# A change to a kernel

A Trainium2 kernel in raw Bass. Each change is traced through the code before it is run; then its result is given, and at the end why.

## The inputs

From the reference program:

~~~python
D_MODEL = 2048
BATCH = 1
SEQ = 256
DEPTH = 1
GRID_W = 64
CTX_LEN = 256
EPS = 1e-6
RWKV_HEADS = 16
RWKV_HEAD = 64
RWKV_DIM = RWKV_HEADS * RWKV_HEAD
DECAY_LORA = 96
AAA_LORA = 96
GATE_LORA = 256
N_DIR = 2
DECAY_SCALE = math.exp(-0.5)
LNX_EPS = 64e-5
MLA_HEADS = 16
Q_LORA = 512
KV_LORA = 512
QK_NOPE = 128
QK_ROPE = 64
V_HEAD = 128
ROPE_THETA = 10000.0
ATTN_SCALE = (QK_NOPE + QK_ROPE) ** -0.5
Q_BLOCK = 128
D_FF = 5632
CONV_W = 3
N_BRANCH = 2
RWKV_IN = 3 * RWKV_DIM + N_DIR * DECAY_LORA + N_DIR * AAA_LORA + GATE_LORA
MLA_IN = Q_LORA + KV_LORA + QK_ROPE
GATE_IN = N_BRANCH * D_MODEL
D_IN = RWKV_IN + MLA_IN + GATE_IN
RWKV_SPLITS = [RWKV_DIM, 2 * RWKV_DIM, 3 * RWKV_DIM,
               3 * RWKV_DIM + N_DIR * DECAY_LORA,
               3 * RWKV_DIM + N_DIR * (DECAY_LORA + AAA_LORA)]
DEPTH_2 = 2
D_MIX = D_MODEL
SSD_WIDTH = D_MIX // 2
SSD_HEAD_DIM = 64
SSD_HEADS = SSD_WIDTH // SSD_HEAD_DIM
SSD_GROUPS = 2
SSD_STATE = 128
SSD_CONV = 4
def setup_inputs(seed=0):
    out = dict(first_inputs(seed))
    for name, value in second_inputs(seed + 1).items():
        if name != "x":
            out[name + "_2"] = value
    return out
def setup_inputs(seed=0):
    import zlib
    import numpy as np
    out = dict(_drawn_inputs(seed))
    spreads = {}
    factors = {'norm_mix_pre': 4.386,
     'norm_mix_post': 7.419,
     'norm_ffn_pre': 6.316,
     'norm_ffn_post': 8.0,
     'rwkv_k_k': 6.653,
     'rwkv_k_a': 5.606,
     'rwkv_lnx_w': 8.0,
     'rwkv_lnx_b': 7.663,
     'mla_q_norm': 8.0,
     'mla_kv_norm': 8.0,
     'gate_b': 8.0,
     'ffn_conv_b': 8.0,
     'norm_w_2': 3.899,
     'ssd_conv_b_2': 4.838,
     'ssd_norm_w_2': 6.78,
     'cfm_conv_b_2': 8.0,
     'cfm_ln_w_2': 8.0,
     'cfm_ln_b_2': 8.0,
     'att_q_norm_w_2': 8.0,
     'att_k_norm_w_2': 8.0,
     'att_lambda_q1_2': 8.0,
     'att_lambda_k1_2': 8.0,
     'att_lambda_q2_2': 5.026,
     'att_lambda_k2_2': 3.764,
     'att_subln_w_2': 8.0,
     'ssd_d_2': 64.0}
    for name, (base, spread) in spreads.items():
        noise = np.random.default_rng([zlib.crc32(name.encode()), seed]).standard_normal(out[name].shape)
        drawn = base * np.exp(spread * noise) if base else spread * noise
        out[name] = __import__('jax').numpy.asarray(drawn.astype(out[name].dtype))
    for name, factor in factors.items():
        out[name] = (out[name] * factor).astype(out[name].dtype)
    return out
~~~

## The kernel

This version passes the check below. Parts that the changes do not touch are left out, as marked.

~~~python
import math
from contextlib import ExitStack, contextmanager
import numpy as np
import concourse.bass as bass
from concourse import mybir
F32 = mybir.dt.float32
ACT = mybir.ActivationFunctionType
ALU = mybir.AluOpType
AX = mybir.AxisListType.X
P = 128
T = 256
D = 2048
DC = D // P
EPS = 1e-6
R_DIM, R_HEADS, R_HEAD = 1024, 16, 64
RC = R_DIM // P
DLORA, GLORA = 96, 256
DECAY_SCALE = math.exp(-0.5)
# ... lines 19 to 72 left out
def _pack_front(a):
# ... lines 74 to 78 left out
    first = _tiles(w[:, R_DIM:R_DIM + 512])
# ... lines 80 to 112 left out
def _pack_columns_2(a, l):
# ... lines 114 to 125 left out
    for n, _ in COLS_2:
        if n == 'lam':
            cols.append(lam)
        elif n == 'dt_b':
            cols.append(wide(a['ssd_dt_bias_2'][l]))
        elif n == 'a_log':
            cols.append(wide(a['ssd_a_log_2'][l]))
        else:
# ... lines 134 to 140 stand in the diff
    i = np.arange(P)
    c = {}
    c['ident'] = np.eye(P)
    c['ones'] = np.ones((P, P))
    c['halves'] = (i[:, None] // 64 == i[None, :] // 64).astype(float)
# ... lines 146 to 154 left out
    t = np.arange(T)
    f = (np.float32(10000.0) ** (-np.arange(0, 32, 2, dtype=np.float32) / np.float32(32))).astype(np.float32)
# ... lines 157 to 160 left out
    f2 = (1.0 / (np.float32(10000.0) ** (np.arange(0, 64, 2, dtype=np.float32) / np.float32(64)))).astype(np.float32)
    ang = t[None, :].astype(np.float32) * f2[i % 32][:, None]
    c['cos_att'], c['sin_att'] = np.cos(ang), np.sin(ang)
    c['upto'] = np.stack([(i[:, None] + P * s <= t[None, :]).astype(float) for s in range(2)], 1)
    fwd = np.stack([i[:, None] < i[None, :], i[:, None] <= i[None, :]], 1)
# ... lines 166 to 172 stand in the diff
    future = np.where(i[:, None] >= i[None, :], 0.0, -1e30)
    c['future3'] = np.concatenate([future, np.zeros((P, P)), future], 1)
    return np.concatenate([np.asarray(c[n], np.float32).reshape(P, -1) for n, _ in CONSTS], 1)
class Line:
    def __init__(self, sem):
# ... lines 178 to 197 left out
        before = {}
# ... lines 199 to 210 left out
def build_program(nc, A, out):
    ctx = ExitStack()
    with ctx:
# ... lines 214 to 220 left out
        arena = ctx.enter_context(nc.sbuf_tensor("arena", [P, ARENA], F32))
        ps = ctx.enter_context(nc.psum_tensor("ps", [P, 8, 512], F32))
        A = {**A, **{k: nc.dram_tensor(k, [P, DC * T], F32, kind="Internal").ap() for k in ("keep_h", "keep_o")},
             'keep_v': nc.dram_tensor("keep_v", [P, RC * T], F32, kind="Internal").ap(),
             **{k: nc.dram_tensor(k, [64, 1024], F32, kind="Internal").ap() for k in ("pack", "pack_y", "pack_t")}}
        V, S, G, M = nc.vector, nc.scalar, nc.gpsimd, nc.tensor
        def line(name):
            return Line(ctx.enter_context(nc.semaphore(name)))
        def view(off, *dims):
            n = int(np.prod(dims))
            assert off + n <= ARENA, (off, dims)
            v = arena[:, off:off + n]
            if len(dims) == 1:
                return v
            names = "abcde"[:len(dims)]
            return v.rearrange(f"p ({' '.join(names)}) -> p {' '.join(names)}",
                               **{x: d for x, d in zip(names, dims)})
        def C(name, *dims):
            at, n = CON[name]
            v = con[:, at:at + n]
            if len(dims) < 2:
                return v
            names = "abcde"[:len(dims)]
            return v.rearrange(f"p ({' '.join(names)}) -> p {' '.join(names)}",
                               **{x: d for x, d in zip(names, dims)})
# ... lines 246 to 252 left out
        dve_step, act_step, pool_step = line("dve_step"), line("act_step"), line("pool_step")
# ... lines 254 to 260 left out
        def stream_weights(sp):
            def load(n, s):
                sp.dma_start(ring[:, s].rearrange("p k n -> p (k n)"),
                                               A['weights'][n, :, :] if isinstance(n, int) else
                                               A['weights'][bass.ds(n, 1), :, :].rearrange("a p n -> p (a n)"))\
                    .then_inc(filled[s].sem, filled[s].up(sp, 16))
            def loads(first, n):
                with turns(sp, n // SLOTS, {slot_left: SLOTS, **{f: 16 for f in filled}}) as i:
                    for s in range(SLOTS):
                        sp.wait_ge(slot_left.sem, slot_left.due(sp))
# ... lines 271 to 273 left out
            sp.wait_ge(slot_left.sem, slot_left.due(sp))
            for n in range(SLOTS, ADA_TILES):
                sp.wait_ge(slot_left.sem, slot_left.due(sp))
# ... lines 277 to 331 left out
        def rms(X, chunks, width, feats, sq, rstd, bank=0):
            step = max(1, chunks // 4)
            def act(a, squares=True, root=True):
                for c in range(0, chunks if squares else 0, step):
                    S.activation(sq[:, c:c + step], X[:, c:c + step], ACT.Square).then_inc(squared.sem, squared.up(a))
# ... lines 337 to 457 left out
        def front_act(a):
# ... lines 459 to 463 left out
            def row(g):
                a.wait_ge(row_mm.sem, g + 1)
                S.copy(rows[:, g % 2], ps[:, 7, :]).then_inc(row_ready.sem, 1)
# ... lines 467 to 483 left out
        def front_dve(v):
# ... lines 485 to 495 left out
            def scale(j):
# ... lines 497 to 523 left out
        def shift(eng, step, X, parts, segs, mu, tmp):
# ... lines 525 to 528 left out
            E.tensor_tensor(tmp[:, :, 1:T - 1], X[:, :, 0:T - 2], X[:, :, 2:T], ALU.add)\
                .then_inc(step.sem, step.up(eng))
            E.tensor_copy(tmp[:, :, 0:1], X[:, :, 1:2]).then_inc(step.sem, step.up(eng))
            E.tensor_copy(tmp[:, :, T - 1:T], X[:, :, T - 2:T - 1]).then_inc(step.sem, step.up(eng))
            eng.wait_ge(step.sem, step.now(eng))
            E.tensor_scalar(tmp, tmp, 0.5, None, ALU.mult).then_inc(step.sem, step.up(eng))
            eng.wait_ge(step.sem, step.now(eng))
            E.tensor_tensor(tmp, tmp, X, ALU.subtract).then_inc(step.sem, step.up(eng))
            eng.wait_ge(step.sem, step.now(eng))
            t2 = tmp.rearrange("p (c s) t -> p c (s t)", s=n)
            E.tensor_tensor(t2, t2, mu.unsqueeze(2).to_broadcast([parts, mu.shape[1], n * T]), ALU.mult)\
                .then_inc(step.sem, step.up(eng))
            eng.wait_ge(step.sem, step.now(eng))
            E.tensor_tensor(X, X, tmp, ALU.add).then_inc(step.sem, step.up(eng))
            eng.wait_ge(step.sem, step.now(eng))
# ... lines 544 to 558 left out
        def late_sums(v, first, last):
            for n in range(first, last):
                s, b, kt = n % LATE_SLOTS, n // 4, n % 4
                v.wait_ge(late_in[s].sem, late_in[s].due(v, 16))
                for k in range(WK):
                    c = csil[:, kt * WK + k, 1:2]
                    if kt == 0 and k == 0:
                        ins = V.tensor_scalar(part[:, b], late[:, s, k], c, None, ALU.mult)
                    else:
                        v.wait_ge(late_summed.sem, late_summed.now(v))
                        ins = V.scalar_tensor_tensor(part[:, b], late[:, s, k], c, part[:, b], ALU.mult, ALU.add)
                    ins.then_inc(late_summed.sem, late_summed.up(v))
# ... lines 571 to 593 left out
        def win_act(a):
            def evict(dst, src):
                a.wait_ge(win.full[0].sem, win.full[0].due(a))
                S.copy(dst, src).then_inc(win.free[0].sem, win.free[0].up(a))
# ... lines 598 to 607 left out
            S.copy(cq[:], ps[:, 0:4, 0:T]).then_inc(act_step.sem, act_step.up(a))
# ... lines 609 to 673 left out
        def latents_dve(v):
# ... lines 675 to 682 left out
            V.tensor_tensor(kr, ps[:, 2, 0:T], C('sin_mla'), ALU.mult).then_inc(dve_step.sem, dve_step.up(v))
# ... lines 684 to 711 left out
        def mla_pe(p):
            slot_of = {}
            def unit(g, u):
# ... lines 715 to 726 left out
                first = u in ("qr", "qn0", "kn0", "v0")
# ... lines 728 to 826 left out
        def mla_act(a):
            rw_loads(a)
            def unit_copy(g, u):
                a.wait_ge(unit_mm.sem, unit_made(g, u))
                S.copy(unit_into(g, u), ps[:, unit_bank(u), :]).then_inc(unit_act.sem, 1)
            def exps(g, h):
                b0 = score_banks(g, h)
                a.wait_ge(s_max.sem, 4 * g + h + 1)
                for qt in range(2):
                    ins = S.activation(pr[:, h % 2, qt], ps[:, b0 + qt, :], ACT.Exp,
                                       bias=mx[:, h % 2, 2 + qt:3 + qt], scale=ATTN_SCALE,
                                       accum_out=mx[:, h % 2, 4 + qt:5 + qt])
                ins.then_inc(s_exp.sem, 1)
# ... lines 840 to 924 left out
        HF = 4
        JOBS = 8
        y_acc, k_acc = view(0, RC, T), view(2048, RC, T)
        upw = view(4096, 2, 2, R_DIM)
        RB = 20992
        scratch = ring[:].rearrange("p s k n -> p (s k n)")
        AR = scratch[:, 0:4096].rearrange("p (b c l t) -> p b c l t", b=2, c=HF, l=2)
        PX = scratch[:, 4096:8192].rearrange("p (b x h t) -> p b x h t", b=2, x=2, h=8)
        BT, KT, tC = view(RB, 2, HF, T), view(RB + 2048, 2, HF, T), view(RB + 4096, HF, T)
        tok = view(RB + 5120, 2, 2, 512)
        MR = view(RB + 7168, 2, 8, 2, P)
        TR = view(RB + 11264, 2, 8, P)
        Gv = view(RB + 13312, 2, 512)
        U0, U = view(RB + 14336, 2, 512), view(RB + 15360, 2, 512)
# ... lines 939 to 945 stand in the diff
        fm, fr = view(RB + 21760, 2, 2, HF), view(RB + 21776, 2, 2, HF)
        ksq = view(RB + 7168, RC, 2 * T)
        kk_of = [view(0, RC, T), kv[:, 0:RC, 0:T]]
        one_less = small[:, 0:RC]
        L = {n: line(f"rw_{n}") for n in (
            "w_mm a_mm tri_mm p_mm t_mm mr_mm tr_mm g_mm z5_mm x5_mm z6_mm fin_mm u0_mm u_mm s_mm sr_mm y_mm "
            "sig_in a_in dec_in kd_in ab_ready kt_ready r_ready p_in pk_out pk_in subst yt_in y_out unpacked "
            "tok_in mr_in tr_in g_in z5_in x5_in z6_in fin_in zero5 zero6 u0_in u_in s_in sr_in y_in "
            "v_mm v_in sq_in ss_mm root_in inv_in kkb_mm kk_in ones_in").split()}
        ev = {n: x.sem for n, x in L.items()}
# ... lines 956 to 960 left out
        def direction(n, x):
            return x if n // 2 % 2 == 0 else 1 - x
# ... lines 963 to 980 left out
        def rw_sp(sp):
            scr, scr_y, scr_t = A['pack'], A['pack_y'], A['pack_t']
            blocks = lambda m, x, b: m[x * 32 + b * 8:x * 32 + b * 8 + 8, :].rearrange("h (r s) -> r h s", r=32)
            for n in range(JOBS):
                px = PX[:, n % 2]
                sp.wait_ge(ev['p_in'], 2 * n + 2)
                for x in range(2):
                    for b in range(4):
                        o = 32 * b
                        sp.dma_start(blocks(scr, x, b), px[o:o + 32, x, :, o:o + 32]).then_inc(ev['pk_out'], 16)
# ... lines 991 to 1003 stand in the diff
                    for b in range(d, 3 + d):
                        o, at = 32 * b, 32 * (b % 2)
                        sp.dma_start(Yx[o:o + 32, x, :, at:at + 32], blocks(other, x, b)).then_inc(ev['unpacked'], 16)
            sp.wait_ge(ring_free.sem, 1)
        def rw_pe(p):
            vtok = lambda n, x, h: kv[:, RC + n % 2 * HF + h % 4,
                                      n // 4 * T + x * P + h // 4 * 64:n // 4 * T + x * P + h // 4 * 64 + 64]
            def values():
                p.wait_ge(rw_zero.sem, 3)
                for g in range(8):
# ... lines 1014 to 1016 left out
                    for c in range(2):
                        for t in range(2):
                            at = g // 4 * T + t * P
                            mm = M.transpose(ps[:, bank, (2 * c + t) * P:(2 * c + t + 1) * P],
                                             kv[:, RC + g % 4 * 2 + c, at:at + P], C('ident'))
                    mm.then_inc(ev['v_mm'], 1)
            def key_sums():
                for c in range(RC):
                    p.wait_ge(ev['sq_in'], c + 1)
                    mm = M.matmul(ps[64:80, 0, :], C('heads')[:, c * 16:(c + 1) * 16], ksq[:, c],
# ... lines 1027 to 1034 left out
            def decay_loras(n):
                s, hf, q, i, b = job(n)
                for x in range(2):
                    at = q * T + x * P
                    mm = M.matmul(ps[:, x, :], wa[0:DLORA + 1, direction(n, x), at:at + P],
                                  upw[0:DLORA + 1, 0, direction(n, x), hf * 512:hf * 512 + 512], start=True, stop=True)
                mm.then_inc(ev['w_mm'], 1)
            def rate_loras(n):
                s, hf, q, i, b = job(n)
                for c in range(HF):
                    for x in range(2):
                        at, d, f = q * T + x * P, direction(n, x), (hf * HF + c) * P
                        mm = M.matmul(ps[:, 2 + c // 2, c % 2 * T + x * P:c % 2 * T + x * P + P],
                                      upw[0:DLORA + 1, 1, d, f:f + P], wa[0:DLORA + 1, 2 + d, at:at + P],
                                      start=True, stop=True)
                mm.then_inc(ev['a_mm'], 1)
            def cumulate(n):
                p.wait_ge(ev['sig_in'], n + 1)
# ... lines 1053 to 1061 stand in the diff
                p.wait_ge(ev['ab_ready'], n + 1)
                for x in range(2):
                    t = slice(x * P, x * P + P)
                    for c in range(HF):
                        for e in (0, 64):
                            rows, lane = BT[e:e + 64, b, c, t], AR[e:e + 64, b, c, 0, t]
                            lhs, rhs = (rows, lane) if direction(n, x) == 0 else (lane, rows)
                            mm = M.matmul(ps[:, 4 + 2 * x + e // 64, c * P:(c + 1) * P], lhs, rhs, start=True, stop=True)
                    mm.then_inc(ev['p_mm'], 1)
            def turn_over(n):
                p.wait_ge(ev['p_in'], 2 * n + 2)
                p.wait_ge(ev['kt_ready'], n + 1)
                for k, src in enumerate((BT, KT)):
# ... lines 1075 to 1078 left out
                    for x in range(2):
                        for c in range(HF):
                            mm = M.transpose(ps[:, 6 - 2 * k + x, c * P:(c + 1) * P],
                                             src[:, n % 2, c, x * P:x * P + P], C('ident'))
                        mm.then_inc(ev['t_mm'], 1)
            def key_products(n):
                b, emit = n % 2, n >= 4
                if n == 0:
                    p.wait_ge(ev['kk_in'], 1)
                if 1 <= n <= 6:
                    p.wait_ge(ev['s_in'], 2 * n)
                if n - 1 >= 4:
                    p.wait_ge(ev['y_in'], 2 * (n - 1 - 4) + 2)
# ... lines 1092 to 1125 left out
            def key_values(n):
                emit = n >= 4
                for x in range(2):
                    p.wait_ge(ev['mr_in'], mr_count(n, 4 if emit else x + 1))
# ... lines 1130 to 1134 left out
            def merge_32_first(n):
                p.wait_ge(ev['p_in'], min(2 * n + 4, 2 * JOBS))
# ... lines 1137 to 1182 left out
            def state_values(n, x):
# ... lines 1184 to 1189 left out
                for c in range(HF):
                    for e in (0, 64):
                        mm = M.matmul(ps[:, 2 * x + e // 64, c * 64:(c + 1) * 64], AR[e:e + 64, b, c, 0, t],
                                      st[e:e + 64, hf * HF + c], start=True, stop=True)
                mm.then_inc(ev['u0_mm'], 1)
            def state_reads(n, x):
# ... lines 1196 to 1198 left out
                if n + 1 < JOBS:
# ... lines 1200 to 1202 left out
                t, st = slice(x * P, x * P + P), St[:, direction(n, x)]
                for c in range(HF):
                    for e in (0, 64):
                        mm = M.matmul(ps[e:e + 64, 4 + x, c * P:(c + 1) * P], st[e:e + 64, hf * HF + c],
                                      AR[e:e + 64, b, c, 1, t], start=True, stop=True)
                mm.then_inc(ev['sr_mm'], 1)
            def chain(n):
                s, hf, q, i, b = job(n)
                emit = q == 1
# ... lines 1212 to 1214 left out
                for x in range(2):
                    p.wait_ge(ev['u0_in'], 2 * n + x + 1)
                    for h in range(8):
                        o = slice(h * 64, (h + 1) * 64)
                        mm = M.matmul(ps[:, 6 + x, o], px[:, x, h], U0[:, x, o], start=True, stop=True)
# ... lines 1220 to 1225 stand in the diff
                            o = ps[64 * e:64 * e + 64, x, c * 64:(c + 1) * 64]
                            M.matmul(o, tok[:, 1, x, at], vtok(n, x, h), start=True, stop=False)
# ... lines 1228 to 1233 stand in the diff
                                h = 4 * e + c
                                o = ps[64 * e:64 * e + 64, 2 + x, c * P:(c + 1) * P]
                                M.matmul(o, vtok(n, x, h), MR[:, x, h, 1], start=True, stop=False)
# ... lines 1237 to 1247 stand in the diff
            key_sums()
            p.wait_ge(ev['root_in'], 1)
            p.wait_ge(ev['v_in'], 8)
            p.wait_ge(ev['ones_in'], 1)
            loras(0)
            cumulate(0)
            p.wait_ge(ev['a_in'], 1)
            key_norms(0, 0)
            p.wait_ge(ev['dec_in'], 1)
            own_products(0)
            for n in range(JOBS):
                more = n + 1 < JOBS
                if n == 3:
                    key_norms(1, 2)
# ... lines 1262 to 1269 stand in the diff
                key_products(n)
                if n >= 4:
                    rate_products(n)
                if more:
                    p.wait_ge(ev['dec_in'], n + 2)
# ... lines 1275 to 1277 left out
                    own_products(n + 1)
                state_values(n, 0)
                state_reads(n, 0)
                merge_32_first(n)
# ... lines 1282 to 1287 stand in the diff
        def rw_act(a):
            def key_squares():
                for c in range(RC):
# ... lines 1291 to 1318 stand in the diff
                a.wait_ge(ev['a_in'], n + 1)
                for c in range(HF):
                    f = hf * HF + c
                    ins = S.activation(KT[:, b, c], BT[:, b, c], ACT.Identity, scale=K('k_a', f),
                                       bias=one_less[:, f:f + 1])
                ins.then_inc(ev['kd_in'], 1)
            def turned(n):
                for k in range(2):
                    for x in range(2):
                        a.wait_ge(ev['t_mm'], 4 * n + 2 * k + x + 1)
                        S.copy(tok[:, k, x], ps[:, 6 - 2 * k + x, :]).then_inc(ev['tok_in'], 1)
            def key_values(n):
                for x in range(2):
                    a.wait_ge(ev['g_mm'], 2 * n + x + 1)
# ... lines 1333 to 1339 stand in the diff
                a.wait_ge(ev['z5_mm'], n + 1)
                w5 = ps[:, 6, :].rearrange("p (x h t) -> p x h t", x=2, h=8)
                S.copy(W5[32:64], w5[32:64])
                S.copy(W5[96:128], w5[96:128]).then_inc(ev['z5_in'], 1)
                a.wait_ge(ev['x5_mm'], n + 1)
                x5 = ps[:, 7, :].rearrange("p (x h t) -> p x h t", x=2, h=8)
                for x in range(2):
                    if direction(n, x) == 0:
                        S.copy(px[0:32, x, :, 32:64], x5[0:32, x])
                        S.copy(Yx[32:64, x, :, 0:32], x5[32:64, x])
                        ins = S.copy(px[64:96, x, :, 96:128], x5[64:96, x])
                    else:
                        S.copy(px[32:64, x, :, 0:32], x5[32:64, x])
                        S.copy(Yx[64:96, x, :, 32:64], x5[64:96, x])
                        ins = S.copy(px[96:128, x, :, 64:96], x5[96:128, x])
                ins.then_inc(ev['x5_in'], 1)
                reads_copy(n, 1)
                for x in range(2):
                    a.wait_ge(ev['z6_mm'], 2 * n + x + 1)
                    S.copy(W6[64:128, x], ps[64:128, 6 + x, :].rearrange("p (h t) -> p h t", h=8))\
                        .then_inc(ev['z6_in'], 1)
                for x in range(2):
                    a.wait_ge(ev['fin_mm'], 2 * n + x + 1)
                    src = ps[:, 6 + x, :].rearrange("p (h t) -> p h t", h=8)
                    if direction(n, x) == 0:
                        ins = S.copy(px[0:64, x, :, 64:128], src[0:64])
                    else:
                        ins = S.copy(px[64:128, x, :, 0:64], src[64:128])
                    ins.then_inc(ev['fin_in'], 1)
            def reads_copy(n, x):
                s, hf, q, i, b = job(n)
                if q == 1 and i == 0:
                    a.wait_ge(ev['sr_mm'], 2 * (n - 4) + x + 1)
                    S.copy(y_acc[:, hf * HF:hf * HF + HF, x * P:(x + 1) * P],
# ... lines 1374 to 1390 stand in the diff
                    key_rates(n + 1)
                key_values(n)
                merges(n)
                chain(n)
        def rw_pool(g):
            def reads(n):
                s, hf, q, i, b = job(n)
                g.wait_ge(ev['dec_in'], n + 1)
                G.tensor_tensor(AR[:, b, :, 1], AR[:, b, :, 1], rr[:, hf * HF:hf * HF + HF], ALU.mult)\
                    .then_inc(ev['r_ready'], 1)
                g.wait_ge(ev['r_ready'], n - 3)
            def clear(n):
                px = PX[:, n % 2]
                x = 0 if direction(n, 0) == 1 else 1
# ... lines 1405 to 1414 left out
            for n in range(-1, JOBS):
                if n + 2 < JOBS and n + 2 >= 4:
                    reads(n + 2)
                if n + 1 < JOBS:
                    clear(n + 1)
        def rw_dve(v):
            def step(ins):
                ins.then_inc(dve_step.sem, dve_step.up(v))
                v.wait_ge(dve_step.sem, dve_step.now(v))
# ... lines 1424 to 1435 left out
            def own_keys(q, b0):
                v.wait_ge(ev['kkb_mm'], q + 1)
                for c in range(RC):
                    ins = V.scalar_tensor_tensor(kk_of[q][:, c], kv[:, c, q * T:(q + 1) * T], K('k_k', c),
                                                 ps[:, b0 + c // 2, c % 2 * T:(c % 2 + 1) * T], ALU.mult, ALU.mult)
                ins.then_inc(ev['kk_in'], 1)
                v.wait_ge(ev['kk_in'], q + 1)
            def own_factors(n):
# ... lines 1444 to 1451 left out
                V.tensor_tensor(bt, bt, tC, ALU.mult).then_inc(ev['ab_ready'], 1)
            def key_factors(n):
# ... lines 1454 to 1456 left out
                if q == 0:
                    step(V.tensor_tensor(kt, kt, k, ALU.mult))
                    V.tensor_tensor(kt, kt, tC, ALU.mult).then_inc(dve_step.sem, dve_step.up(v))
                elif i == 0:
                    step(V.tensor_tensor(k_acc[:, f], kt, k, ALU.mult))
                    V.tensor_tensor(kt, k_acc[:, f], tC, ALU.mult).then_inc(dve_step.sem, dve_step.up(v))
                else:
                    step(V.tensor_tensor(kt, kt, k, ALU.mult))
                    step(V.tensor_tensor(k_acc[:, f], k_acc[:, f], kt, ALU.add))
                    V.tensor_tensor(kt, kt, tC, ALU.mult).then_inc(dve_step.sem, dve_step.up(v))
# ... lines 1467 to 1473 left out
            def own_products(n):
                for x in range(2):
                    v.wait_ge(ev['p_mm'], 2 * n + x + 1)
                    V.tensor_tensor(PX[:, n % 2, x], ps[:, 4 + 2 * x:6 + 2 * x, :].rearrange("p b (c t) -> p (b c) t", c=4),
                                    over(C('causal', 2, 2, P)[:, 0, 0], 8, P), ALU.mult).then_inc(ev['p_in'], 1)
            def key_products(n):
                emit = n >= 4
                mask = C('causal', 2, 2 * P)
                for x in range(2):
                    d = direction(n, x)
                    if not emit:
# ... lines 1485 to 1494 left out
            def rate_masks(n):
                mask = C('causal', 2, 2 * P)
                for x in range(2 if n >= 4 else 0):
                    v.wait_ge(ev['tr_mm'], 2 * (n - 4) + x + 1)
                    V.tensor_tensor(TR[:, x], ps[:, 2 * x:2 * x + 2, :].rearrange("p b (c t) -> p (b c) t", c=4),
                                    over(mask[:, direction(n, x), P:2 * P], 8, P), ALU.mult).then_inc(ev['tr_in'], 1)
# ... lines 1501 to 1516 stand in the diff
                        ins.then_inc(ev['subst'], 1)
            def first_values(n):
                for x in range(2):
                    v.wait_ge(ev['u0_mm'], 2 * n + x + 1)
                    if x == 0:
                        v.wait_ge(ev['g_in'], 2 * n + 2)
                    V.tensor_tensor(U0[:, x].rearrange("p (b t) -> p b t", b=2), ps[:, 2 * x:2 * x + 2, 0:256],
                                    Gv[:, x].rearrange("p (b t) -> p b t", b=2), ALU.add).then_inc(ev['u0_in'], 1)
            def states(n):
                s, hf, q, i, b = job(n)
                for x in range(2):
                    st = St[:, direction(n, x), hf * HF:hf * HF + HF]
                    v.wait_ge(ev['s_mm'], 2 * n + x + 1)
                    step(V.tensor_tensor(st, st, ps[:, x, 0:256].rearrange("p (c t) -> p c t", c=HF), ALU.add))
                    V.tensor_tensor(st, st, spread(fr[:, b, x], HF, 64), ALU.mult).then_inc(ev['s_in'], 1)
                v.wait_ge(ev['s_in'], 2 * n + 2)
            def outputs(n):
                s, hf, q, i, b = job(n)
                for x in range(2):
                    y = y_acc[:, hf * HF:hf * HF + HF, x * P:(x + 1) * P]
                    bank = lambda k: ps[:, k, :].rearrange("p (c t) -> p c t", c=HF)
# ... lines 1538 to 1542 left out
                    V.tensor_tensor(y, y, bank(2 + x), ALU.add).then_inc(ev['y_in'], 1)
                v.wait_ge(ev['y_in'], 2 * (n - 4) + 2)
# ... lines 1545 to 1617 left out
        def post_dve(v):
# ... lines 1619 to 1636 left out
            for c in range(RC):
                ins = V.tensor_scalar(yc[:, c], yc[:, c], K('lnx_w', c), K('lnx_b', c), ALU.mult, ALU.add)
                ins.then_inc(dve_step.sem, dve_step.up(v))
# ... lines 1640 to 1669 left out
        def drain(eng, copy, half, n_turns, dst):
# ... lines 1671 to 1687 left out
        def merge_act(a):
# ... lines 1689 to 1691 left out
            drain(a, S.copy, 0, 2, yb)
            drain(a, S.copy, 0, 2, yb[:, DC:])
# ... lines 1694 to 1696 left out
            with turns(a, 4, {**bg.per(), gate_in: 2, gate_used: 2}) as i:
                for h in range(2):
                    a.wait_ge(bg.full[h].sem, bg.full[h].due(a))
                    a.wait_ge(gate_used.sem, gate_used.due(a))
                    for s in range(4):
                        ins = S.activation(gt[:, h, s], ps[:, 4 * h + s, 0:T], ACT.Sigmoid,
                                           bias=K('gate_b', 0, 2 * DC)[:, bass.ds(i * 8 + (4 * h + s), 1)])
                        if s == 3:
                            ins.then_inc(gate_in.sem, gate_in.up(a))
# ... lines 1706 to 1733 left out
        def wait(eng, name, n=1):
# ... lines 1735 to 1739 left out
        def out_pe(p, ktiles, moving, before, second=None, squares=4):
# ... lines 1741 to 1798 left out
        def wout_act(a):
# ... lines 1800 to 1802 left out
            for k in range(DC):
                ins = S.activation(hs[:, k, 0:T], xT[:, k], ACT.Copy, scale=cx2[:, k:k + 1])
            ins.then_inc(nb["xs"].sem, nb["xs"].up(a))
# ... lines 1806 to 1845 left out
        def ffn_act(a):
# ... lines 1847 to 1849 left out
            with turns(a, FB, {conv_ready: 1, gelu_ready: 1}) as i:
                a.wait_ge(conv_ready.sem, conv_ready.due(a))
                for s in range(4):
                    ins = S.activation(ge[:, s], cv[:, s], ACT.Gelu_apprx_tanh,
                                       bias=K('conv_b', 0, FC)[:, bass.ds(i * 4 + s, 1)])
                ins.then_inc(gelu_ready.sem, gelu_ready.up(a))
# ... lines 1856 to 1937 left out
        def norm2_act(a, l):
# ... lines 1939 to 1941 left out
            for g in range(4):
                wait(a, "scaled")
                for c in range(4 * g, 4 * g + 4):
                    ins = S.activation(hB[:, c], hB[:, c], ACT.Copy, scale=K2(l, 'norm', c))
                ins.then_inc(nb["hb"].sem, nb["hb"].up(a))
# ... lines 1947 to 1960 left out
        def mix_pe(p, l):
            block = lambda n, extra=None: column_block(p, mb, n % 2, 4, lambda kc: hB[:, kc, :], extra=extra)
            second = lambda bank: ps[:, bank, T:2 * T]
            def cumulative():
                p.wait_ge(N['z_in'].sem, N['z_in'].due(p))
                p.wait_ge(N['a_in'].sem, N['a_in'].due(p))
# ... lines 1967 to 1972 left out
            def sums(bank, src):
# ... lines 1974 to 2023 left out
        def mix_act(a, l):
# ... lines 2025 to 2027 left out
            def drain_block(half, dst, extra=()):
# ... lines 2029 to 2031 left out
                S.copy(dst, ps[:, 4 * half:4 * half + 4, 0:T]).then_inc(act_step.sem, act_step.up(a))
# ... lines 2033 to 2044 left out
            S.activation(adt[:], adt[:], ACT.Exp, scale=-1.0).then_inc(act_step.sem, act_step.up(a))
            a.wait_ge(act_step.sem, act_step.now(a))
            S.activation(ea, K2(l, 'a_log', 0, 16), ACT.Exp).then_inc(N['ea'].sem, N['ea'].up(a))
# ... lines 2048 to 2078 left out
            S.copy(vT[:], ps[:, 2:4, :]).then_inc(act_step.sem, act_step.up(a))
# ... lines 2080 to 2082 left out
        def cfm_taps(eng, step, E, l, chunks):
            for c in chunks:
                E.tensor_scalar(cc[:, c], cu[:, c], K2(l, 'c_conv_w', 4 * (CFM_K - 1) + c),
                                               K2(l, 'c_conv_b', c), ALU.mult, ALU.add)\
                    .then_inc(step.sem, step.up(eng))
                eng.wait_ge(step.sem, step.now(eng))
            for j in range(1, CFM_K):
                for c in chunks:
                    if E is G:
                        E.tensor_scalar(ctap[:, j:T], cu[:, c, 0:T - j],
                                                       K2(l, 'c_conv_w', 4 * (CFM_K - 1 - j) + c), None, ALU.mult)\
                            .then_inc(step.sem, step.up(eng))
                        eng.wait_ge(step.sem, step.now(eng))
                        E.tensor_tensor(cc[:, c, j:T], cc[:, c, j:T], ctap[:, j:T], ALU.add)\
                            .then_inc(step.sem, step.up(eng))
                        eng.wait_ge(step.sem, step.now(eng))
                        continue
                    E.scalar_tensor_tensor(cc[:, c, j:T], cu[:, c, 0:T - j],
                                                          K2(l, 'c_conv_w', 4 * (CFM_K - 1 - j) + c), cc[:, c, j:T],
                                                          ALU.mult, ALU.add)\
                        .then_inc(step.sem, step.up(eng))
                    eng.wait_ge(step.sem, step.now(eng))
# ... lines 2105 to 2111 left out
        def mix_dve(v, l):
# ... lines 2113 to 2131 left out
            V.scalar_tensor_tensor(av[:], dtv[:], -1.0, over(ea, 2, S_HEADS), ALU.mult, ALU.mult)\
                .then_inc(N['a_in'].sem, N['a_in'].up(v))
            v.wait_ge(N['a_in'].sem, N['a_in'].now(v))
# ... lines 2135 to 2137 left out
            for n, c in enumerate(XORD):
# ... lines 2139 to 2145 left out
                for j in range(1, 4):
                    ins = V.scalar_tensor_tensor(dst[:, j:T], src[:, 0:T - j], K2(l, 's_conv_w', 12 * (3 - j) + c),
                                                 dst[:, j:T], ALU.mult, ALU.add)
                    ready = N['conv'] if j == 3 else dve_step
                    ins.then_inc(ready.sem, ready.up(v))
# ... lines 2151 to 2176 left out
            for half in range(2):
# ... lines 2178 to 2180 left out
                V.tensor_tensor(m, m, over(C('sin_att'), 4, T), ALU.mult).then_inc(dve_step.sem, dve_step.up(v))
                V.tensor_tensor(x, x, over(C('cos_att'), 4, T), ALU.mult).then_inc(dve_step.sem, dve_step.up(v))
# ... lines 2183 to 2196 left out
                V.tensor_tensor(cbm[:, g, 0:T], ps[:, 4 + g, 0:T], C('upto', 2, T)[:, 0], ALU.mult)\
                    .then_inc(dve_step.sem, dve_step.up(v))
                V.tensor_tensor(cbm[:, g, T:T + P], ps[:, 4 + g, T:T + P], C('upto', 2, T)[:, 1, P:T], ALU.mult)\
# ... lines 2200 to 2203 left out
        def ssd_pe(p):
            def sums(h):
# ... lines 2206 to 2226 left out
        def ssd_act(a):
            for h in range(S_HEADS):
                a.wait_ge(N['diff'].sem, N['diff'].due(a))
                S.activation(dd[:, h % 2], dd[:, h % 2], ACT.Exp).then_inc(N['dec'].sem, N['dec'].up(a))
            a.wait_ge(N['y_out'].sem, N['y_out'].due(a))
            rms_s[1](a, root=False)
        def ssd_dve(v, l):
# ... lines 2234 to 2266 left out
            v.sem_inc(N['y_out'].sem, N['y_out'].up(v))
# ... lines 2268 to 2270 left out
        def att_pe(p):
# ... lines 2272 to 2295 left out
            p.wait_ge(N['y_out'].sem, N['y_out'].due(p))
# ... lines 2297 to 2320 left out
        def att_act(a):
            def exps(h):
                a.wait_ge(at['s_max'].sem, at['s_max'].due(a))
                b = h % 2
                for c in range(2):
                    for qt, (lo, hi) in enumerate(((0, P), (P, P + T))):
                        n = 2 * c + qt
                        ins = S.activation(sa[:, b, c, lo:hi], sa[:, b, c, lo:hi], ACT.Exp,
                                           bias=small[:, 16 * b + 4 + n:16 * b + 5 + n], scale=1.0 / 8,
                                           accum_out=small[:, 16 * b + 8 + n:16 * b + 9 + n])
                ins.then_inc(at['s_exp'].sem, at['s_exp'].up(a))
            def turn(h):
                a.wait_ge(at['t_mm'].sem, at['t_mm'].due(a))
                S.copy(wT[:, h % 2], ps[:, 4 + h % 2, 0:384]).then_inc(at['t_in'].sem, at['t_in'].up(a))
# ... lines 2335 to 2345 left out
        def att_dve(v, l):
# ... lines 2347 to 2371 left out
            def mix(h):
# ... lines 2373 to 2380 left out
                for qt, (lo, hi) in enumerate(((0, P), (P, P + T))):
# ... lines 2382 to 2385 left out
                    ins = V.scalar_tensor_tensor(wt[:, b, lo:hi], sa[:, b, 0, lo:hi], r[:, qt:qt + 1],
                                                 sa[:, b, 1, lo:hi], ALU.mult, ALU.subtract)
                    ready = at['w_in'] if qt else dve_step
                    ins.then_inc(ready.sem, ready.up(v))
# ... lines 2390 to 2529 left out
def _inputs(a):
    a = {k: np.asarray(v) for k, v in a.items()}
    fm = lambda x: x.reshape(T, DC, P).transpose(2, 1, 0).reshape(P, DC * T)
# ... lines 2533 to 2558 left out
~~~

## The check

Each version is built for the chip and then run in the instruction-level simulator with its race detector on. The run must end, and the outputs must be finite and agree with the reference within bounds. A version can fail by a data race, a semaphore race, a deadlock, NaN or inf, wrong values, a read of memory that it has not written, or a refusal by the build. The simulator fills memory that was never written with NaN and refuses most reads of bytes that still belong to an earlier tile. The race detector takes semaphore waits and drains, with what follows from them, as order. Queue order serves between TensorE's matmuls and transposes, except in the row-tile case below; on another engine it does not order a compute instruction's write after an earlier compute instruction's read, whatever the distance. It also counts as data races, when nothing orders them, two engines on one PSUM bank and 32-partition quadrant, reads included; two matmuls from different row tiles of one tiling mode into one bank and quadrant; and two Pool instructions in which different Q7 cores both read or both write the same 16 partitions, the cores being counted from each operand's start partition. A wait on an engine's compute instruction covers its earlier compute instructions. Most reads of SBUF or PSUM bytes last written under another tensor's name are refused, padding included.

## Change 1, to the kernel above

~~~diff
--- before.py
+++ after.py
@@ -134,7 +134,7 @@
             cols.append(_columns(np.asarray(parts[n]).reshape(-1)))
     return np.concatenate(cols, 1)
 CONSTS = [('ident', P), ('ones', P), ('halves', P), ('rot_mla', P), ('rot_att', P), ('cos_mla', T), ('sin_mla', T),
-          ('cos_att', T), ('sin_att', T), ('upto', 2 * T), ('causal', 2 * 2 * P), ('tri', 2 * 2 * P),
+          ('cos_att', T), ('sin_att', T), ('upto', 2 * T), ('causal', 2 * 2 * P), ('sums', 2 * (P + 1)),
           ('heads', 8 * 16), ('fold', 2), ('future3', 3 * P)]
 CON, N_CON = _places(CONSTS)
 def _constants():
@@ -166,7 +166,8 @@
     bwd = np.stack([i[:, None] > i[None, :], i[:, None] >= i[None, :]], 1)
     c['causal'] = np.stack([fwd, bwd], 1)
     to_mid = np.stack([i <= 63, i >= 63], 1).astype(float)
-    c['tri'] = c['causal'] - to_mid[:, :, None, None]
+    j = np.arange(P + 1)[None, :]
+    c['sums'] = np.stack([i[:, None] < j, i[:, None] >= j], 1) - to_mid[:, :, None]
     head = lambda n: 2 * n + i // 64
     c['heads'] = np.stack([head(n)[:, None] == np.arange(16)[None, :] for n in range(8)], 1)
     c['fold'] = i[:, None] % 32 == np.arange(2)[None, :]
@@ -939,7 +940,7 @@
         W6, W5 = view(RB + 20480, 2, 8, 64), view(RB + 15360, 2, 8, 32)
         St = view(RB + 16384, 2, RC, 64)
         Yx = view(RB + 17408, 2, 8, 64)
-        pk, Yk, YTk = (view(RB + 18432 + 1024 * n, 32, 32)[0:64] for n in range(3))
+        pk, YTk = (view(RB + 18432 + 2048 * n, 32, 32)[0:64] for n in range(2))
         ptmp = view(RB + 21504, 256)[0:64]
         headT = view(RB + 18432, RC, P)[64:80]
         inv = view(RB + 19456, 2 * T)[64:80]
@@ -991,13 +992,13 @@
                 sp.wait_ge(ev['pk_out'], 128 * (n + 1))
                 sp.dma_start(pk.rearrange("p r s -> p (r s)"), scr).then_inc(ev['pk_in'], 16)
                 sp.wait_ge(ev['subst'], n + 1)
-                sp.dma_start(scr_y, Yk.rearrange("p r s -> p (r s)")).then_inc(ev['y_out'], 16)
+                sp.dma_start(scr_y, pk.rearrange("p r s -> p (r s)")).then_inc(ev['y_out'], 16)
                 sp.wait_ge(ev['yt_in'], n + 1)
                 sp.dma_start(scr_t, YTk.rearrange("p r s -> p (r s)")).then_inc(ev['y_out'], 16)
                 sp.wait_ge(ev['y_out'], 32 * (n + 1))
                 for x in range(2):
                     d = direction(n, x)
-                    kept, other = (scr_t, scr_y) if d == 0 else (scr_y, scr_t)
+                    kept, other = (scr_y, scr_t) if d == 0 else (scr_t, scr_y)
                     for b in range(4):
                         o = 32 * b
                         sp.dma_start(px[o:o + 32, x, :, o:o + 32], blocks(kept, x, b)).then_inc(ev['unpacked'], 16)
@@ -1053,9 +1054,9 @@
                 sig = KT[:, n % 2].rearrange("p c t -> p (c t)")
                 for x in range(2):
                     for c in range(HF):
-                        mm = M.matmul(ps[:, 4 + 2 * x + c // 2, c % 2 * T:c % 2 * T + T],
+                        mm = M.matmul(ps[:, 4 + 2 * x + c // 2, c % 2 * T:c % 2 * T + P + 1],
                                       sig[:, x * 512 + c * P:x * 512 + (c + 1) * P],
-                                      C('tri', 2, 2 * P)[:, direction(n, x)], start=True, stop=True)
+                                      C('sums', 2, P + 1)[:, direction(n, x)], start=True, stop=True)
                 mm.then_inc(ev['tri_mm'], 1)
             def own_products(n):
                 b = n % 2
@@ -1220,6 +1221,8 @@
                     mm.then_inc(ev['u_mm'], 1)
                 for x in range(2):
                     p.wait_ge(ev['u_in'], 2 * n + x + 1)
+                    if n + 2 < JOBS and x == 0:
+                        p.wait_ge(ev['sig_in'], n + 3)
                     for c in range(HF if s < 3 else 0):
                         for e in range(2):
                             at, h = slice((2 * c + e) * 64, (2 * c + e + 1) * 64), 4 * e + c
@@ -1228,6 +1231,8 @@
                             mm = M.matmul(o, tok[:, 0, x, at], U[:, x, h * 64:(h + 1) * 64], start=False, stop=True)
                     if s < 3:
                         mm.then_inc(ev['s_mm'], 1)
+                    if emit and n + 2 < JOBS:
+                        p.wait_ge(ev['a_in'], n + 3)
                     if emit:
                         for c in range(HF):
                             for e in range(2):
@@ -1237,11 +1242,8 @@
                                 mm = M.matmul(o, U[:, x, h * 64:(h + 1) * 64], TR[:, x, h], start=False, stop=True)
                         mm.then_inc(ev['y_mm'], 1)
             def loras(n):
-                m = n - 2
-                if m >= 0 and m // 2 < 3:
-                    p.wait_ge(ev['s_in'], 2 * m + 2)
-                if m >= 4:
-                    p.wait_ge(ev['y_in'], 2 * (m - 4) + 2)
+                if n >= 2:
+                    p.wait_ge(ev['u0_in'], 2 * (n - 2) + 2)
                 decay_loras(n)
                 rate_loras(n)
             values()
@@ -1262,8 +1264,9 @@
                 if n == 0:
                     p.wait_ge(ev['kk_in'], 1)
                 turn_over(n)
+                if n == 0:
+                    loras(1)
                 if more:
-                    loras(n + 1)
                     p.wait_ge(ev['tok_in'], 4 * n + 4)
                     cumulate(n + 1)
                     p.wait_ge(ev['a_in'], n + 2)
@@ -1282,6 +1285,8 @@
                 state_values(n, 1)
                 merge_32_second(n)
                 state_reads(n, 1)
+                if n + 2 < JOBS:
+                    loras(n + 2)
                 merge_64(n)
                 chain(n)
             p.sem_inc(ring_free.sem, 1)
@@ -1291,28 +1296,30 @@
                     S.activation(ksq[:, c], kv[:, c], ACT.Square, scale=K('k_k', c)).then_inc(ev['sq_in'], 1)
                 a.wait_ge(ev['ss_mm'], 1)
                 S.activation(inv, ps[64:80, 0, :], ACT.Sqrt).then_inc(ev['root_in'], 1)
-            def gates(n):
-                b = n % 2
+            def decay_gates(n):
                 a.wait_ge(ev['w_mm'], n + 1)
-                S.activation(KT[:, b].rearrange("p c t -> p (c t)"), ps[:, 0:2, :].rearrange("p b t -> p (b t)"),
+                S.activation(KT[:, n % 2].rearrange("p c t -> p (c t)"), ps[:, 0:2, :].rearrange("p b t -> p (b t)"),
                              ACT.Sigmoid).then_inc(ev['sig_in'], 1)
+            def rate_gates(n):
                 a.wait_ge(ev['a_mm'], n + 1)
-                S.activation(BT[:, b].rearrange("p c t -> p (c t)"), ps[:, 2:4, :].rearrange("p b t -> p (b t)"),
+                S.activation(BT[:, n % 2].rearrange("p c t -> p (c t)"), ps[:, 2:4, :].rearrange("p b t -> p (b t)"),
                              ACT.Sigmoid).then_inc(ev['a_in'], 1)
             def decays(n):
                 s, hf, q, i, b = job(n)
                 a.wait_ge(ev['tri_mm'], n + 1)
-                sums = ps[:].rearrange("p b t -> p (b t)")[:, 2048:4096]\
-                    .rearrange("p (x c l t) -> p x c l t", x=2, c=HF, l=2)
-                by_x = lambda m: m.rearrange("p c (x t) -> p x c t", x=2)
-                S.activation(by_x(AR[:, b, :, 0]), sums[:, :, :, 0], ACT.Exp, scale=-DECAY_SCALE)
-                S.activation(by_x(tC), sums[:, :, :, 1], ACT.Exp, scale=DECAY_SCALE)
-                if q == 1:
-                    S.activation(by_x(AR[:, b, :, 1]), sums[:, :, :, 1], ACT.Exp, scale=-DECAY_SCALE)
+                if 2 <= n:
+                    a.wait_ge(ev['s_in'], 2 * (n - 2) + 2)
+                sums = ps[:].rearrange("p b t -> p (b t)")[:, 2048:4096].rearrange("p (x c t) -> p x c t", x=2, c=HF)
                 for x in range(2):
-                    first, last = (0, P - 1) if direction(n, x) == 0 else (P - 1, 0)
-                    S.activation(fm[:, b, x], sums[:, x, :, 0, first], ACT.Exp, scale=DECAY_SCALE)
-                    ins = S.activation(fr[:, b, x], sums[:, x, :, 1, last], ACT.Exp, scale=-DECAY_SCALE)
+                    t = slice(x * P, (x + 1) * P)
+                    first, last = (0, P) if direction(n, x) == 0 else (P, 0)
+                    less, upto = (slice(0, P), slice(1, P + 1)) if direction(n, x) == 0 else (slice(1, P + 1), slice(0, P))
+                    S.activation(AR[:, b, :, 0, t], sums[:, x, :, less], ACT.Exp, scale=-DECAY_SCALE)
+                    S.activation(tC[:, :, t], sums[:, x, :, upto], ACT.Exp, scale=DECAY_SCALE)
+                    if q == 1:
+                        S.activation(AR[:, b, :, 1, t], sums[:, x, :, upto], ACT.Exp, scale=-DECAY_SCALE)
+                    S.activation(fm[:, b, x], sums[:, x, :, first], ACT.Exp, scale=DECAY_SCALE)
+                    ins = S.activation(fr[:, b, x], sums[:, x, :, last], ACT.Exp, scale=-DECAY_SCALE)
                 ins.then_inc(ev['dec_in'], 1)
             def key_rates(n):
                 s, hf, q, i, b = job(n)
@@ -1333,7 +1340,7 @@
                     S.copy(Gv[:, x], ps[:, (4 if n >= 4 else 6) + x, :]).then_inc(ev['g_in'], 1)
             def turn_inverse(n):
                 a.wait_ge(ev['subst'], n + 1)
-                S.copy(YTk.rearrange("p r s -> p s r"), Yk).then_inc(ev['yt_in'], 1)
+                S.copy(YTk.rearrange("p r s -> p s r"), pk).then_inc(ev['yt_in'], 1)
             def merges(n):
                 px = PX[:, n % 2]
                 reads_copy(n, 0)
@@ -1374,17 +1381,22 @@
                            ps[:, 4 + x, :].rearrange("p (c t) -> p c t", c=HF)).then_inc(ev['sr_in'], 1)
             def chain(n):
                 for x in range(2):
+                    if n + 2 < JOBS:
+                        (decay_gates, rate_gates)[x](n + 2)
                     a.wait_ge(ev['u_mm'], 2 * n + x + 1)
                     S.copy(U[:, x], ps[:, 6 + x, :]).then_inc(ev['u_in'], 1)
             key_squares()
-            gates(0)
+            decay_gates(0)
+            rate_gates(0)
             decays(0)
             key_rates(0)
             for n in range(JOBS):
                 more = n + 1 < JOBS
                 turned(n)
+                if n == 0:
+                    decay_gates(1)
+                    rate_gates(1)
                 if more:
-                    gates(n + 1)
                     decays(n + 1)
                 turn_inverse(n)
                 if more:
@@ -1501,16 +1513,15 @@
             def substitute(n, rows):
                 if 0 in rows:
                     v.wait_ge(ev['pk_in'], 16 * (n + 1))
-                    step(V.tensor_copy(Yk, pk.rearrange("p r s -> p s r")))
-                    step(V.memset(Yk.rearrange("p r s -> p (r s)")[:, 0:1024:33], 1.0))
+                    step(V.memset(pk.rearrange("p r s -> p (r s)")[:, 0:1024:33], 1.0))
                 for j in rows:
                     if j == 0:
                         continue
                     m = 31 - j
-                    t = ptmp[:, 0:m * j].rearrange("p (i c) -> p i c", i=m)
-                    step(V.tensor_tensor(t, pk[:, j, j + 1:32].unsqueeze(2).to_broadcast([64, m, j]),
-                                         Yk[:, j, 0:j].unsqueeze(1).to_broadcast([64, m, j]), ALU.mult))
-                    ins = V.tensor_tensor(Yk[:, j + 1:32, 0:j], Yk[:, j + 1:32, 0:j], t, ALU.add)
+                    t = ptmp[:, 0:m * j].rearrange("p (c i) -> p c i", i=m)
+                    step(V.tensor_tensor(t, pk[:, 0:j, j].unsqueeze(2).to_broadcast([64, j, m]),
+                                         pk[:, j, j + 1:32].unsqueeze(1).to_broadcast([64, j, m]), ALU.mult))
+                    ins = V.tensor_tensor(pk[:, 0:j, j + 1:32], pk[:, 0:j, j + 1:32], t, ALU.add)
                     if j < 30:
                         step(ins)
                     else:
~~~

### Trace

1. Hunks in order.
- `CONSTS`: `tri` (512 columns) becomes `sums` (258).
- `c['sums']`: shape (128, 2, 129).
- `pk, YTk`: `Yk` disappears; `pk` is at RB+18432 and `YTk` at RB+20480.
- `rw_sp`: `scr_y` is stored from `pk`; `kept` and `other` are swapped.
- `cumulate`: 129 output columns per chunk in banks 4-7.
- PE `chain`: new waits on `sig_in` and `a_in`.
- `loras`: the `s_in` and `y_in` waits go, and a `u0_in` wait comes.
- PE loop: `loras(1)` after `turn_over(0)`; `loras(n + 2)` after `state_reads(n, 1)`.
- ACT: `gates` is split, `decays` reads one set of sums and waits on `s_in`, and the gates move into `chain`.
- DVE `substitute`: runs in place in `pk`.

2. Do the new sums give the old values? Direction 0: column j holds `i < j`. Strict i<t is column t, and inclusive i<=t is column t+1. The code takes `less` = 0:128 and `upto` = 1:129. Direction 1 holds `i >= j`: strict i>t is column t+1, inclusive is column t, and the slices are exchanged. The old `first` was strict at 0 (direction 0) or 127 (direction 1), which are columns 0 and 128. The old `last` was inclusive at 127 or 0, which are columns 128 and 0. Both match. `to_mid[:, :, None]` is (128, 2, 1) and broadcasts. The values are identical.

3. PSUM layout. Chunk c of x goes to bank 4+2x+c//2, columns c%2*256 to +129; the largest end is 385, under 512. The view `(x c t)` has strides 1024, 256 and 1, which names the same places. Columns 129 to 255 are never read, since every slice ends at or before 129. Inputs are [128, 4, 128] against `AR[:, b, :, 0, t]` of the same shape, and `sums[:, x, :, first]` is [128, 4] against `fm[:, b, x]`. FP32 starts at an odd column are element aligned, which the Trainium skill's SBUF page allows. Whether another left-out line still names `tri` cannot be seen.

4. Is in-place substitution right? `pk` is the masked product, strictly upper, in both directions. The old update was `Yk[i,c] += pk[j,i]*Yk[j,c]` for i>j, c<j. The new one is `pk[c,i] += pk[c,j]*pk[j,i]`. It needs `pk[j,i]` original at step j. Row j changes only at steps j'>j, because rows written are `0:j'`. So at j=1, row 1 is original while row 0 is updated for i>=2; at j=15, row 15 is untouched; at j=30 only column 31 is written. Entry `pk[c,j]` received steps c+1 to j-1, so it is final, given ascending rows. The diagonal ones enter no product (c<j, i>j). `ptmp` holds at most 15*16=240 of 256 elements. Both inputs start at partition 0, one quadrant, and each step waits for the last.

5. Orientation of the results. `pk` now holds the upper inverse, and `S.copy(YTk.rearrange(...), pk)` makes `YTk` its lower transpose. Before, `scr_y` was lower and `scr_t` upper; direction 0 kept `scr_t` (upper). Now direction 0 keeps `scr_y`, which is upper. Direction 1 kept lower and now takes `scr_t`, which is lower. `other` follows in the same way, so the swap matches exactly.

6. Can the next load overwrite `pk` while it is read? SP waits `y_out` at 32(n+1), the sum of both stores, and waits `yt_in` at n+1 for the ACT copy. The next `pk_in` DMA comes later on SP. DVE starts only at `pk_in` 16(n+2). No reader is left open. The memory between is also clear: `pk` ends at RB+19456, and `headT` and `inv` lie on partitions 64-79.

7. Early `loras(n + 2)` writes banks 0-3. Who used them last? `state_values(n, x)` wrote banks 2x and 2x+1, and `first_values` reads them and raises `u0_in`. The wait `2 * (n - 2) + 2` called with n+2 is 2n+2: 2 for n=0, 8 for n=3, 12 for n=5, exactly both reads. Older readers had to be finished before `state_values` wrote those banks. For `loras(1)`, `kk_in` 1 covers `own_keys(0, 0)` on banks 0-3.

8. Are the gates read before banks 0-3 are written again? `chain(n)` writes the state product in banks 0 and 1: PE first waits `sig_in` n+3, the count after `decay_gates(n+2)`. Outputs go into banks 2 and 3 after `a_in` n+3. For n<4 there is no `a_in` wait. At n=2, could `key_norms(1, 2)` of the next trip write banks 2-5 too soon? ACT's x=1 trip issues `rate_gates(4)` before the U copy, and PE waits `u_in` 6 in `chain(2)`. That covers the earlier ACT read. `key_products` follows `a_in` n+2 anyway.

9. The gates write `KT[:, n%2]` and `BT[:, n%2]` of job n+2 while job n is unfinished. On PE, the readers of job n's copies are `cumulate(n)`, `turn_over(n)`, key and rate products and `own_products(n)`. All precede `loras(n + 2)` on PE, so `w_mm` n+3 and `a_mm` n+3 cover them. The printed part of `chain` does not read `KT`. DVE's factors come before `kt_ready`, which `turn_over` awaits; its exact increment is left out. Then `sig` sits in `KT` until `cumulate(n+2)`; job n+1 uses the other half.

10. What did the removed waits protect? The `s_in` wait kept `fr[:, b]` from being overwritten before `states(n-2)`; `decays` now waits `s_in` 2(n-2)+2 itself. For n=7 that is 12, which job 5 supplies. Banks 0-3 against `states(n-1)` and `outputs(n-1)` are held by `key_products`: `s_in` 2n for 1..6 and `y_in` 2(n-5)+2. For banks 4 and 5, `turn_over(n)` already wrote them before the old `loras(n+1)` wait, so that wait was not their guard; the guard is in left-out lines.

11. Deadlock? Iteration 0: PE issues `turn_over(0)`, then `loras(1)`; ACT turns, gates 1, decays 1. Iteration n: PE stops at `u0_in` 2n+2. DVE needs `u0_mm` (issued) and `g_in` 2n+2. ACT raises `g_in` in `key_values(n)`, before `merges(n)`, so it does not need `merge_64`. DVE substitution for n+1 needs SP transfers only. Then ACT in `chain` waits `w_mm` n+3 (issued) and `u_mm` 2n+1; PE issues both u products before it waits `u_in` and `sig_in`. With x=0 and n=4, PE waits `a_in` 7; ACT needs only `a_mm` 7 after its first U copy. At n=6 and 7 all new waits drop out. ACT's `s_in` wait in `decays(n+1)` is 2n, which PE formerly awaited before the same gates, so no cycle is added. The DVE main loop is not printed.

12. Counters: `sig_in`, `a_in` and `s_in` each have one incrementing engine and are only waited upward, so a new waiter adds no ambiguous increment. The Pool's `reads` still follows `dec_in`, and `AR` of job n+1 is rewritten after `tri_mm`, later than the PE readers of job n-1.

13. Weighing: no fault is found in values, order or counts. The riskiest new access is ACT's `rate_gates(n + 2)` reading banks 2 and 3 and writing `BT` during `chain(n)`; `a.wait_ge(ev['a_mm'], n + 1)` closes its start, and `p.wait_ge(ev['a_in'], n + 3)` with the `u_in` order closes its end. What remains is in unprinted lines. The forecast is a pass.

Verdict before the run: it passes the check (chance of passing: 82 in 100).

### Result

The version passed the check. It also gave the right result on a Trainium2 chip.

## Why change 1 passed

A near version failed with a data race:

~~~text
RaceCondition: Single-core race (core 0)
WRITE(arena) without proper synchronization with prior op READ(arena) which is DVE instruction #587, but this WRITE is only synchronized with DVE instructions through #554.
Prior Instruction I-12232 : DVE TensorTensor wait:S[dve_step]>=190 out=[dt.float32@arena_set+37376:[[43480, 128], [1, 256]]] in=[dt.float32@arena_set+37376:[[43480, 128], [1, 256]], dt.float32@arena_set+42768:[[43480, 128], [1, 4], [0, 64]]] op=AluOpType.mult  update:S[rw_s_in]++1
[cut]
~~~

From that version to this one:

~~~diff
--- before.py
+++ after.py
@@ -1308,4 +1308,6 @@
                 s, hf, q, i, b = job(n)
                 a.wait_ge(ev['tri_mm'], n + 1)
+                if 2 <= n:
+                    a.wait_ge(ev['s_in'], 2 * (n - 2) + 2)
                 sums = ps[:].rearrange("p b t -> p (b t)")[:, 2048:4096].rearrange("p (x c t) -> p x c t", x=2, c=HF)
                 for x in range(2):
~~~

The weakest place is the small array `fr`. `decays(n)` on ACT rewrites `fr[:, b, x]`, and jobs n and n-2 share `b`. DVE's `states(n - 2)` reads it in `V.tensor_tensor(st, st, spread(fr[:, b, x], HF, 64), ALU.mult)` and then raises `s_in`. Before the change, `loras(n)` on PE waited `s_in` 2(n-2)+2, and ACT inherited that order through `w_mm` and `a_mm`. Now `loras` waits only `u0_in`, which DVE raises before it reads `fr`. For n=2, `cumulate(n)` comes before the next `s_in` wait on PE, in `key_products(n - 1)`, so `tri_mm` gives no order either. The added `a.wait_ge(ev['s_in'], 2 * (n - 2) + 2)` restores it.

The near version differs only by that wait. Its message shows a read at arena 42768, which is RB+21776, the start of `fr`, with output at 37376, the start of `St`, and an update of `rw_s_in`. The later write is not named; it is likely ACT's `Exp` into `fr`. The deciding rule is the check's: a write over bytes that another engine reads needs semaphore order. The run also gave the right result on the chip.

The trace in hindsight. The forecast was right. Step 10 decided it: it named `fr[:, b]`, the removed `s_in` wait and its replacement, with 12 for n=7 supplied by job 5. The last step nevertheless ranked `rate_gates` and `BT` as the riskiest access, while the near run broke at `fr`. Step 11 is false in "At n=6 and 7 all new waits drop out": trip 6 still runs `decays(7)`, which waits `s_in` 12. No deadlock follows, since job 5 supplies it. Step 7's "Older readers had to be finished" rested on left-out waits, as did the guard of banks 4 and 5 in step 10 and the DVE main loop in step 11. The pass settles these for the check.

To carry over. When a producer's wait is weakened so that it can run earlier, list every buffer the old wait protected through later engines, small per-job factors included, and find for each a wait that comes after its last reader.
